# A change to a kernel

A Trainium2 kernel in raw Bass. Each change is traced through the code before it is run; then its result is given, and at the end why.

## The inputs

From the reference program:

~~~python
D_MODEL = 1024
BATCH = 1
SEQ = 512
DEPTH = 1
ATTN_HEADS = 8
HEAD_DIM = 64
ATTN_WIDTH = ATTN_HEADS * HEAD_DIM
MOBA_BLOCK = 256
MOBA_TOPK = 3
MOBA_QCHUNK = 128
REL_BUCKETS = 32
REL_MAX_DISTANCE = 2048
GMLP_WIDTH = D_MODEL // 2
GMLP_GROUPS = 8
GMLP_GROUP_DIM = GMLP_WIDTH // GMLP_GROUPS
GMLP_CHUNK = 128
PEER_HEADS = 8
PEER_NKEYS = 128
PEER_EXPERTS = PEER_NKEYS * PEER_NKEYS
PEER_QDIM = 128
PEER_HALF = PEER_QDIM // 2
PEER_TOPK = 16
PEER_TOKCHUNK = 128
IN_WIDTH = 3 * ATTN_WIDTH + 2 * GMLP_WIDTH + 2 * D_MODEL
NORM_EPS = 1e-6
NEG_INF = -1e30
kernel_name = "hybrid_moba_gmlp_peer_block"
_drawn_inputs = setup_inputs
def setup_inputs(seed: int = 0) -> dict:
    key = jax.random.key(seed)
    ks = jax.random.split(key, 24)
    f32 = jnp.float32
    L = DEPTH
    def nrm(k, shape, scale):
        return jax.random.normal(k, shape, f32) * scale
    return {
        "x": nrm(ks[0], (BATCH, SEQ, D_MODEL), 1.0),
        "c": nrm(ks[1], (BATCH, D_MODEL), 1.0),
        "ada_w": nrm(ks[2], (L, D_MODEL, 6 * D_MODEL), 0.5 * D_MODEL ** -0.5),
        "ada_b": nrm(ks[3], (L, 6 * D_MODEL), 0.02),
        "pre_g1": 1.0 + nrm(ks[4], (L, D_MODEL), 0.02),
        "post_g1": 1.0 + nrm(ks[5], (L, D_MODEL), 0.02),
        "w_in": nrm(ks[6], (L, D_MODEL, IN_WIDTH), D_MODEL ** -0.5),
        "gmlp_ln_g": 1.0 + nrm(ks[7], (L, GMLP_WIDTH), 0.02),
        "gmlp_ln_b": nrm(ks[8], (L, GMLP_WIDTH), 0.02),
        "gmlp_w_s": nrm(ks[9], (L, GMLP_GROUPS, GMLP_CHUNK, GMLP_CHUNK), GMLP_CHUNK ** -0.5),
        "gmlp_b_s": 1.0 + nrm(ks[10], (L, GMLP_GROUPS, GMLP_CHUNK), 0.02),
        "rel_bias": nrm(ks[11], (REL_BUCKETS, ATTN_HEADS), 0.5),
        "w_branch_attn": nrm(ks[12], (L, ATTN_WIDTH, D_MODEL), ATTN_WIDTH ** -0.5),
        "w_branch_gmlp": nrm(ks[13], (L, GMLP_WIDTH, D_MODEL), GMLP_WIDTH ** -0.5),
        "w_out": nrm(ks[14], (L, D_MODEL, D_MODEL), D_MODEL ** -0.5),
        "pre_g2": 1.0 + nrm(ks[15], (L, D_MODEL), 0.02),
        "post_g2": 1.0 + nrm(ks[16], (L, D_MODEL), 0.02),
        "peer_w_query": nrm(ks[17], (L, D_MODEL, PEER_HEADS * PEER_QDIM), D_MODEL ** -0.5),
        "peer_sub_keys": nrm(ks[18], (L, 2, PEER_NKEYS, PEER_HALF), PEER_HALF ** -0.5),
        "peer_u": nrm(ks[19], (L, PEER_EXPERTS, D_MODEL), D_MODEL ** -0.5),
        "peer_v": nrm(ks[20], (L, PEER_EXPERTS, D_MODEL), D_MODEL ** -0.5),
    }
def setup_inputs(seed=0):
    import zlib
    import numpy as np
    out = dict(_drawn_inputs(seed))
    spreads = {}
    factors = {'gmlp_ln_g': 3.466, 'gmlp_ln_b': 3.648, 'gmlp_b_s': 2.87, 'post_g2': 8.0}
    for name, (base, spread) in spreads.items():
        noise = np.random.default_rng([zlib.crc32(name.encode()), seed]).standard_normal(out[name].shape)
        drawn = base * np.exp(spread * noise) if base else spread * noise
        out[name] = jnp.asarray(drawn.astype(out[name].dtype))
    for name, factor in factors.items():
        out[name] = (out[name] * factor).astype(out[name].dtype)
    return out
~~~

## The kernel

This version passes the check below. Parts that the changes do not touch are left out, as marked.

~~~python
from contextlib import ExitStack
import math
import numpy as np
import concourse.bass as bass
from concourse import mybir
P = 128
D = 1024
S = 512
NT = S // P
KD = D // P
HALF = 512
H, DH = 8, 64
AW = H * DH
GW = D // 2
G, GD = 8, 64
BUCKETS, MAX_DIST = 32, 2048
PH, NK, QD = 8, 128, 128
TOPK = 16
# ... lines 19 to 23 left out
U32 = mybir.dt.uint32
# ... lines 25 to 33 left out
GRP, XGRP = 4, 2
EXTRA = (1, 3)
PART = 3
ROWS = GRP + XGRP
DT = NT - 1
EX = P // 2
DS = DT * P - EX
STEP = 4
# ... lines 42 to 50 stand in the diff
    nf = np.maximum(n, exact).astype(np.float32)
    large = exact + (np.log(nf / np.float32(exact)) / np.float32(math.log(MAX_DIST / exact))
# ... lines 53 to 59 left out
def in_and_ada(n):
    jobs = [("in", n // 2, 2 * (n % 2) + i) for i in range(2)]
# ... lines 62 to 67 left out
    at = 4 + 2 * h if h < 4 else 8 + h
# ... lines 69 to 71 left out
JOBS = {}
for _names in (
# ... lines 74 to 81 left out
     + gates_behind(h) + [("pv", h)]],
# ... lines 83 to 95 stand in the diff
  u_exp, u_by_key, v_exp, hot, ident_in, anti_in, out):
    bias_dram = nc.dram_tensor("bias_scratch", [H, 2 * S], F32, kind="Internal").ap()
    ctx = ExitStack()
    with ctx:
        def sb(name, shape, dt=F32):
            return ctx.enter_context(nc.sbuf_tensor(name, shape, dt))
        def sem(name):
            return ctx.enter_context(nc.semaphore(name))
        base_byte = -(-nc.sbuf_base // 64) * 64
        def at(name, kb, shape, dt=F32):
            t = nc.alloc_sbuf_tensor_at(name, shape, dt, offset=base_byte + int(kb * 1024))
            return t[tuple(slice(None) for _ in shape)]
        xr = at("xr", 0, [P, NT, D])
# ... lines 109 to 117 left out
        nat = at("nat", 35.5, [P, NT, D])
        bias = at("bias", 35.5, [P, H, S])
# ... lines 120 to 125 left out
        kT = at("kT", 143.5, [P, NT, S])
# ... lines 127 to 134 left out
        gains = at("gains", 0, [P, 3, D])
        sums = at("sums", 12, [P, 2, HALF])
# ... lines 137 to 148 stand in the diff
        top = at("top", 171, [P, 2 * PH, TOPK])
        top_i = at("top_i", 172, [P, 2 * PH, TOPK], U32)
        best = at("best", 173, [P, PH, TOPK])
        shifted = at("shifted", 173.5, [P, 2, P])
# ... lines 153 to 163 stand in the diff
                    m[:, 1024:1280].rearrange("p (n k) -> p n k", n=2 * PH))
# ... lines 165 to 167 left out
        h2_hi = at("h2_hi", split_at, [P, KD, DS], F32R)
        h2_lo = at("h2_lo", split_at + 10, [P, KD, DS], F32R)
        picksT = at("picksT", 178.5, [P, 3, DS])
        h2x = at("h2x", 203.5, [P, D])
# ... lines 172 to 183 stand in the diff
        u_hi = at("u_hi", 137.5, [P, 2, KD, P], F32R)
        u_lo = at("u_lo", 145.5, [P, 2, KD, P], F32R)
# ... lines 186 to 190 left out
        u_rows = at("u_rows", 35.5, [P, ROWS, D])
        v_rows = at("v_rows", 59.5, [P, ROWS, D])
        acc_x = at("acc_x", 24, [P, D])
        fold = at("fold", 83.5, [P, 2, EX])
        y_out = at("y_out", 99.5, [P, DT, D])
# ... lines 196 to 210 left out
        one = cols(49)
        four_picks = small[:, 216:224].rearrange("p (a j) -> p a j", a=2)
# ... lines 213 to 223 left out
        banks = [ctx.enter_context(nc.psum_tensor(f"bank{i}", [P, HALF], F32)) for i in range(8)]
# ... lines 225 to 238 stand in the diff
        def multiplied(eng, *jobs):
            for b, n in last_of(jobs).items():
                eng.wait_ge(bank_full[b], n)
        def group(kind):
            return [j for j in JOBS if j[0] == kind]
        x_in = [sem(f"x_in{t}") for t in range(NT)]
# ... lines 245 to 257 left out
        merged, x_new, h2_ready, idx_ready = (sem(n) for n in ("merged", "x_new", "h2_ready", "idx_ready"))
        wq_in, expd_ready, h2_hi_done, h2_lo_done, picks_ready, hot1_act, hot2_pool, hots_dve, apart_done = (
            sem(n) for n in ("wq_in", "expd_ready", "h2_hi_done", "h2_lo_done", "picks_ready", "hot1_act",
                             "hot2_pool", "hots_dve", "apart_done"))
        w_full, w_staged, picks_copied = sem("w_full"), sem("w_staged"), sem("picks_copied")
        picked, merge_read, own_gelu_done = (
            sem(n) for n in ("picked", "merge_read", "own_gelu_done"))
        w_stored = [sem(f"w_stored{i}") for i in range(2)]
        w_slice = [sem(f"w_slice{i}") for i in range(len(SLICES))]
        u_raw_in, v_raw_in, w_row_in = ([sem(f"{n}{q}") for q in range(STEP)]
                                        for n in ("u_raw_in", "v_raw_in", "w_row_in"))
        u_hi_done, u_lo_done, v_hi_done, v_lo_done, a_full, gel_done, gated_done, g_hi_done, g_lo_done, v_done = (
# ... lines 270 to 277 stand in the diff
            for n in ("idx_u_set", "idx_v_set", "u_rows_in", "v_rows_in", "u_rows_used", "v_rows_used"))
        coef_tick, acc_tick = sem("coef_tick"), sem("acc_tick")
        chunks_summed, mods_ready = sem("chunks_summed"), sem("mods_ready")
# ... lines 281 to 287 stand in the diff
        def turn(j, q):
            return j // STEP + 1
# ... lines 290 to 315 left out
        def _(sp):
# ... lines 317 to 372 left out
                sp.dma_start(w_row[:, q], w_rows[b]).then_inc(w_row_in[q], 16)
# ... lines 374 to 399 stand in the diff
            def refill(n, q):
                b = n * STEP + q
# ... lines 402 to 410 left out
            for q in range(1, len(SLICES)):
                sp.wait_ge(w_slice[q], 16)
            with sp.Fori(1, N_STEP - 1) as n:
# ... lines 414 to 425 stand in the diff
            chain = [0]
# ... lines 427 to 430 left out
            def norm(k, t):
                pool.wait_ge(sq_ready, NORM_NO[k, t])
                link(pool.tensor_scalar(ms(k, t), sumsq(k, t), 1.0 / D, EPS, ALU.mult, ALU.add))
                pool.tensor_tensor(rstd(k, t), ms(k, t), mhalf, ALU.pow).then_inc(rstd_ready, 1)
# ... lines 435 to 450 left out
            for t in range(NT):
                pool.wait_ge(v_var, t + 1)
                link(pool.tensor_scalar(v_ms(t), mv(t)[:, 1:2], 1.0, EPS, ALU.mult, ALU.add))
# ... lines 454 to 464 stand in the diff
                pool.tensor_copy(ix[:, slots], idx_by[:, at_n, slots].rearrange("p o s -> p (o s)")).then_inc(ix_set[part], 1)
                pool.wait_ge(ix_set[part], n + 1)
                pool.nop().then_inc(pool_passed, 1)
                for s in range(part * PART, (part + 1) * PART):
                    pool.indirect_dma_start(out=rows[:, s], out_offset=None, in_=table,
                                            in_offset=bass.IndirectOffsetOnAxis(ap=ix[:, s:s + 1], axis=0))\
                        .then_inc(landed[part], 16)
            def gather_u(n, part):
# ... lines 473 to 479 stand in the diff
                    pool.nop().then_inc(pool_passed, 1)
                if not isinstance(n, int) or n:
                    pool.wait_ge(hot2_pool, n)
                    pool.nop().then_inc(pool_passed, 1)
                four = slice(token, token + 4) if isinstance(token, int) else bass.ds(token, 4)
                pool.tensor_copy(four_picks, picksT[:, 1:3, four]).then_inc(picks_copied, 1)
# ... lines 486 to 514 stand in the diff
                for part in range(2):
                    pool.wait_ge(u_rows_used[part], n + 1)
                    pool.nop().then_inc(pool_passed, 1)
                    gather_u(n + 1, part)
                for part in range(2):
                    pool.wait_ge(v_rows_used[part], n + 1)
# ... lines 521 to 528 left out
            for t in range(DT):
                pool.wait_ge(y_squared, 2 * t + 3)
                a, b = (y_sq[:, 2 * t + f:2 * t + f + 1] for f in range(2))
                link(pool.tensor_scalar(a, a, b, D * EPS, ALU.add, ALU.add))
                pool.tensor_tensor(y_rstd[:, t:t + 1], a, mhalf, ALU.pow).then_inc(y_normed, 1)
# ... lines 534 to 544 stand in the diff
                o = start(*job)
                for k, (a, b) in enumerate(pairs):
                    last = pe.matmul(o[:, :], a, b, start=(k == 0), stop=(k == len(pairs) - 1))
                full(last, *job)
            def transposes(job, blocks):
                o = start(*job)
                for k, a in enumerate(blocks):
                    last = pe.transpose(o[:, k * P:(k + 1) * P], a, ident[:, :])
                full(last, *job)
# ... lines 554 to 636 left out
            def mixer_out(t):
                stored(pe, ("mT", t, 0), ("mT", t, 1))
                for f in range(2):
                    product(("y", t, f), [(mT[:, k, t * P:(t + 1) * P], wo[f][:, k, :]) for k in range(KD)])
            mixer_out(0)
# ... lines 642 to 661 stand in the diff
                    for e in range(2):
# ... lines 663 to 705 stand in the diff
                    pe.wait_ge(gel_done, j - 1)
                o = banks[6 + r][:, 0:DS]
                for k in range(KD):
                    pe.matmul(o, u_hi[:, r, k], h2_hi[:, k], start=(k == 0), stop=False)
                    pe.matmul(o, u_hi[:, r, k], h2_lo[:, k], start=False, stop=False)
                    last = pe.matmul(o, u_lo[:, r, k], h2_hi[:, k], start=False, stop=(k == KD - 1))
# ... lines 712 to 757 left out
        def _(act):
            def quads(a, t, f):
                return a[:, 4 * f:4 * f + 4, t * P:(t + 1) * P]
            def four(o):
                return o[:, :].rearrange("p (k t) -> p k t", k=4)
# ... lines 763 to 835 left out
            def mixer_out(t):
                for f in range(2):
                    o = take(act, "y", t, f)
                    act.activation(nat[:, t, f * HALF:(f + 1) * HALF], o[:, :], ACT.Copy)\
                        .then_inc(free("y", t, f), 1)
                stored(act, ("y", t, 0), ("y", t, 1))
            sq = [NT]
            def squares_of(k, t, a, spare):
                act.wait_ge(sq_ready, sq[0])
                act.activation(spare, a, ACT.Square, accum_out=sumsq(k, t)).then_inc(sq_ready, 1)
                sq[0] += 1
            def gates_exp(t):
                act.wait_ge(picked, t + 1)
                act.activation(expd[t], shifted[:, t % 2], ACT.Exp).then_inc(expd_ready, 1)
            def x_squares(t):
                act.wait_ge(x_new, t + 1)
                squares_of(2, t, xr[:, t, :], junk2)
# ... lines 853 to 855 left out
            squares_of(1, 0, nat[:, 0, :], junk2)
            mixer_out(1)
# ... lines 858 to 872 stand in the diff
                    act.wait_ge(merge_read, 1)
                for q in range(4):
# ... lines 875 to 941 stand in the diff
            def u_high(j, q):
# ... lines 943 to 967 left out
            def own_gelu(n):
                act.wait_ge(u_rows_used[1], n + 1)
                act.activation(dots_gelu, dots, ACT.Gelu_apprx_tanh).then_inc(own_gelu_done, 1)
            u_high(0, 0)
            u_high(1, 1)
            v_high(0, 0)
            for q in range(STEP):
                block_step(q, q)
            own_gelu(0)
            with act.Fori(1, N_STEP - 1) as n:
                for q in range(STEP):
                    block_step(n * STEP + q, q)
                    if q == 1:
# ... lines 981 to 1002 left out
        def _(dve):
# ... lines 1004 to 1071 left out
            for q in range(4):
                o = take(dve, "mix", q)
                for e in range(2):
                    g = 2 * q + e
                    u = zu[:, :, g * GD:(g + 1) * GD]
                    ins = dve.scalar_tensor_tensor(u, o[:, e * 256:(e + 1) * 256].rearrange("p (n c) -> p n c", n=NT),
# ... lines 1078 to 1103 left out
            for t in range(NT):
                for f in range(2):
# ... lines 1106 to 1113 left out
                    dve.tensor_tensor(ga[:, t, cut], ga[:, t, cut], gg[:, t, cut], ALU.add).then_inc(merged, 1)
            dve.nop().then_inc(merge_read, 1)
            def x_step(t):
                dve.wait_ge(rstd_ready, NORM_NO[1, t])
                dve.wait_ge(x_in[t], 32)
# ... lines 1119 to 1125 stand in the diff
            ticks = [0]
            def tick(ins):
                ticks[0] += 1
                ins.then_inc(dve_tick, 1)
            def settled():
                dve.wait_ge(dve_tick, ticks[0])
            def pick(t):
                stored(dve, *[("sc", t, q) for q in range(4)])
                side = [scores[:, t % 2, n // 2, (n % 2) * NK:(n % 2 + 1) * NK] for n in range(2 * PH)]
                place, place_n, pair, top_f = places_of(t)
# ... lines 1136 to 1148 left out
                for i0, i1, nj in ((0, CORNER, TOPK), (CORNER, TOPK, CORNER)):
                    lo, n = (0, CORNER * TOPK) if i0 == 0 else (CORNER * TOPK, CANDS - CORNER * TOPK)
                    shape = [P, i1 - i0, nj]
                    for h in range(PH):
                        ins = dve.tensor_tensor(
# ... lines 1154 to 1217 left out
            def divide(t):
                dve.wait_ge(expd_ready, t + 1)
                heads = expd[t].rearrange("p (h k) -> p h k", h=PH)
                tick(dve.tensor_reduce(esum, heads, AX, ALU.add))
                settled()
                tick(dve.reciprocal(einv, esum))
                settled()
                dve.tensor_tensor(picks[t][:, 2, :].rearrange("p (h k) -> p h k", h=PH), heads,
                                  einv.unsqueeze(2).to_broadcast([P, PH, TOPK]), ALU.mult).then_inc(picks_ready, 1)
# ... lines 1227 to 1230 left out
            multiplied(dve, *group("mT"))
# ... lines 1232 to 1256 stand in the diff
                                               ALU.mult, ALU.add)
            tick(ins)
            settled()
# ... lines 1260 to 1266 stand in the diff
                    dve.wait_ge(w_full, m * 4 + (r - 3))
# ... lines 1268 to 1270 left out
                    for j in range(4 if r % 2 == 0 else 4 - POOL_ROWS):
                        token = bass.ds(m * 16 + (4 * r + j), 1)
# ... lines 1273 to 1282 stand in the diff
                dve.tensor_tensor(u_lo[:, r], u_raw[:, q], u_hi[:, r].bitcast(F32), ALU.subtract)\
# ... lines 1284 to 1302 left out
            def own(n, q):
                part = q % 2
                slots = range(part * PART, (part + 1) * PART)
                rows_in = 16 * PART
# ... lines 1307 to 1313 stand in the diff
                after_first = not isinstance(n, int) or n > 0
# ... lines 1315 to 1323 left out
                for s in slots:
# ... lines 1325 to 1337 left out
                    ins = dve.scalar_tensor_tensor(into, v_rows[:, s], coef[:, s:s + 1], into, ALU.mult, ALU.add)
                    ins.then_inc(v_rows_used[part] if s % PART == PART - 1 else acc_tick, 1)
# ... lines 1340 to 1357 stand in the diff
                    own(n, q)
# ... lines 1359 to 1363 left out
            dve.wait_ge(v_rows_used[1], N_STEP)
# ... lines 1365 to 1371 stand in the diff
                for f in range(2):
# ... lines 1373 to 1379 stand in the diff
    import concourse.bacc as bacc
    from concourse.bass_utils import run_bass_kernel_spmd
    a = np.asarray
    half = QD // 2
# ... lines 1384 to 1404 left out
~~~

## The check

Each version is built for the chip and then run in the instruction-level simulator with its race detector on. The run must end, and the outputs must be finite and agree with the reference within bounds. A version can fail by a data race, a semaphore race, a deadlock, NaN or inf, wrong values, a read of memory that it has not written, or a refusal by the build. The simulator fills memory that was never written with NaN and refuses most reads of bytes that still belong to an earlier tile.

## Change 1, to the kernel above

~~~diff
--- before.py
+++ after.py
@@ -42,9 +42,10 @@
 N_STEP = NK // STEP
 CORNER = 4
 CANDS = CORNER * TOPK + (TOPK - CORNER) * CORNER
-EARLY = 20
+EARLY = 32
+OWN, SPLIT = NT - 1, NT - 2
 POOL_ROWS = 2
-SLICES = [(0, 8), (8, 48), (48, 96), (96, NK)]
+SLICES = [(0, 8), (8, 64), (64, NK)]
 def bucket_onehot():
     n = (S - 1) - np.arange(2 * S)
     exact = BUCKETS // 2
@@ -83,13 +84,21 @@
     [(a, t, f) for t in range(NT) for f in range(2) for a in ("ba", "bg")],
     [("mT", t, f) for t in range(NT) for f in range(2)],
     [("y", t, f) for t in range(2) for f in range(2)],
-    [job for t in range(NT) for job in
+    [job for t in range(2) for job in
      [("h2T", t, f) for f in range(2)] + [("pq", t, f) for f in range(2)] + [("sc", t, q) for q in range(4)]
-     + [("y", t + 2, f) for f in range(2) if t + 2 < NT]],
-    [("kT", t) for t in range(1, NT)],
+     + [("y", t + 2, f) for f in range(2)]],
+    [("kT", 0)], [("h2T", t, f) for t in range(2, NT) for f in range(2)],
 ):
     for _n in _names:
         JOBS[_n] = len(JOBS)
+BESIDE = [job for t in range(2, NT) for job in [("pq", t, f) for f in range(2)] + [("sc", t, q) for q in range(4)]] \
+    + [("kT", t) for t in range(1, DT)]
+PLACES, _used = {}, [0] * 8
+for _job in list(JOBS) + BESIDE:
+    JOBS.setdefault(_job, len(JOBS))
+    _bank = JOBS[_job] % 8 if _job not in BESIDE else BESIDE.index(_job) % 6
+    PLACES[_job] = (_bank, _used[_bank])
+    _used[_bank] += 1
 NORMS = [(0, t) for t in range(NT)] + [(1, 0), (1, 1), (2, 0), (2, 1), (1, 2), (1, 3), (2, 2), (2, 3)]
 NORM_NO = {norm: n + 1 for n, norm in enumerate(NORMS)}
 def build(nc, x, c, ada_w, ada_b, rows_g, w_in, ln_gb, w_s, b_s, rel, w_branch, w_out, w_query, keys,
@@ -137,12 +146,12 @@
         ada_blk = at("ada_blk", 175.5, [P, 2, KD, HALF])
         gg = at("gg", 191.5, [P, NT, D])
         flipped = at("flipped", 159.5, [P, H, S])
-        h2_0 = at("h2_0", 20, [P, D])
+        h2_own = at("h2_own", 20, [P, D])
         pqT = at("pqT", 24, [P, PH, P])
         acc0 = at("acc0", 28, [P, D])
         skb = at("skb", 32, [P, 2 * NK])
         junk2 = at("junk2", 87.5, [P, D])
-        picks = [at(f"picks{t}", kb, [P, 3, P]) for t, kb in enumerate((175.5, 99.5, 101, 177))]
+        picks = [at(f"picks{t}", kb, [P, 3, P]) for t, kb in enumerate((99.5, 101, 177, 175.5))]
         h2T = at("h2T", 119.5, [P, KD, S])
         wq = at("wq", 135.5, [P, 2, KD, HALF])
         cands = at("cands", 167.5, [P, PH, CANDS])
@@ -153,11 +162,11 @@
         match = at("match", 28, [P, 4 * TOPK, TOPK])
         starts = at("starts", 102.5, [P, P])
         expd = [at(f"expd{e}", kb, [P, P]) for e, kb in enumerate((91.5, 103, 108.5, 109))]
-        h2 = at("h2", 175.5, [P, NT, D])
+        h2 = [at(f"h2_{t}", kb, [P, D]) for t, kb in enumerate((183.5, 187.5, 151.5))] + [h2_own]
         scores = at("scores", 191.5, [P, 2, PH, 2 * NK])
         early, late = (at(f"lists{e}", kb, [P, 1280]) for e, kb in enumerate((92, 103.5)))
         def places_of(t):
-            m = early if t < 2 else late
+            m = early if t == 0 else late
             return (m[:, 0:384].bitcast(U32).rearrange("p (n h k) -> p n h k", n=3, h=PH),
                     m[:, 384:768].rearrange("p (n h k) -> p n (h k)", n=3, h=PH),
                     m[:, 768:1024].rearrange("p (a s) -> p a s", a=2),
@@ -172,12 +181,13 @@
         idx_by = at("idx_by", 182.25, [P, NK // GRP, ROWS], U32)
         ex_picks = at("ex_picks", 183, [P, 2, EX])
         gate_by = at("gate_by", 175.5, [P, NK // GRP, ROWS])
-        apart = at("apart", 32, [P, 4, P])
+        apart = at("apart", 157.5, [P, 4, P])
+        first_hot2 = [at(f"first_hot2_{r}", kb, [P, 4, P]) for r, kb in enumerate((159.5, 161.5))]
         hot1 = [at(f"hot1_{r}", kb, [P, 4, P]) for r, kb in enumerate((163.5, 165.5, 167.5, 169.5))]
         hot2 = [at(f"hot2_{r}", kb, [P, 4, P]) for r, kb in enumerate((24, 26, 171.5, 32))]
         lane_i = at("lane_i", 174.5, [P, P], mybir.dt.int32)
         lane = at("lane", 175, [P, P])
-        staged = [at("staged0", 35.5, [P, NK, P]), at("staged1", 99.5, [P, NK, P])]
+        staged = [at("staged0", 35.5, [P, NK, P]), at("staged1", 99.5, [P, NK, P]), at("staged2", 67.5, [P, NK, EX])]
         u_raw = at("u_raw", 99.5, [P, STEP, KD, P])
         v_raw = at("v_raw", 115.5, [P, STEP, D])
         w_row = at("w_row", 131.5, [P, STEP, DS])
@@ -225,14 +235,14 @@
         bank_full = [sem(f"bank_full{i}") for i in range(8)]
         bank_free = [sem(f"bank_free{i}") for i in range(8)]
         def bank(*job):
-            return banks[JOBS[job] % 8]
+            return banks[PLACES[job][0]]
         def take(eng, *job):
-            eng.wait_ge(bank_full[JOBS[job] % 8], JOBS[job] // 8 + 1)
+            eng.wait_ge(bank_full[PLACES[job][0]], PLACES[job][1] + 1)
             return bank(*job)
         def free(*job):
-            return bank_free[JOBS[job] % 8]
+            return bank_free[PLACES[job][0]]
         def last_of(jobs):
-            return {n % 8: n // 8 + 1 for n in sorted(JOBS[job] for job in jobs)}
+            return {PLACES[job][0]: PLACES[job][1] + 1 for job in sorted(jobs, key=JOBS.get)}
         def stored(eng, *jobs):
             for b, n in last_of(jobs).items():
                 eng.wait_ge(bank_free[b], n)
@@ -270,8 +280,7 @@
             sem(n) for n in ("u_hi_done", "u_lo_done", "v_hi_done", "v_lo_done", "a_full", "gel_done",
                              "gated_done", "g_hi_done", "g_lo_done", "v_done"))
         y_full, y_squared, y_normed = sem("y_full"), sem("y_squared"), sem("y_normed")
-        h2x_out, h2x_in, ex_ready, ex_in, ex_placed = (
-            sem(n) for n in ("h2x_out", "h2x_in", "ex_ready", "ex_in", "ex_placed"))
+        h2x_in, ex_ready, ex_in, ex_placed = (sem(n) for n in ("h2x_in", "ex_ready", "ex_in", "ex_placed"))
         fold_ready, parts_copied, folded = sem("fold_ready"), sem("parts_copied"), sem("folded")
         idx_u_set, idx_v_set, u_rows_in, v_rows_in, u_rows_used, v_rows_used = (
             [sem(f"{n}{part}") for part in range(ROWS // PART)]
@@ -281,7 +290,6 @@
         out_ready, out_stored = sem("out_ready"), sem("out_stored")
         dve_tick, pool_passed, scores_read = sem("dve_tick"), sem("pool_passed"), sem("scores_read")
         w_dram = nc.dram_tensor("w_scratch", [P, NK, DS], F32, kind="Internal").ap()
-        h2x_dram = nc.dram_tensor("h2x_scratch", [EX, D], F32, kind="Internal").ap()
         DS_GROUPS = P // 4
         ALL_GROUPS = DS // 4
         v_rows_by = v_exp.rearrange("(i b) d -> b i d", b=NK)
@@ -374,26 +382,23 @@
             def store_gates(t, lo, hi, signal):
                 sp.wait_ge(w_staged, min(DS_GROUPS * (t + 1), ALL_GROUPS))
                 n = min(P, DS - t * P)
-                sp.dma_start(w_dram[:, lo:hi, t * P:t * P + n], staged[t % 2][:, lo:hi, 0:n]).then_inc(signal, 16)
-            sp.wait_ge(h2_ready, NT)
-            sp.dma_start(h2x_dram, h2[EX:P, NT - 1]).then_inc(h2x_out, 16)
-            sp.wait_ge(h2x_out, 16)
+                sp.dma_start(w_dram[:, lo:hi, t * P:t * P + n], staged[t][:, lo:hi, 0:n]).then_inc(signal, 16)
             sp.wait_ge(scores_read, NT)
             for half in range(2):
-                sp.dma_start(h2x[half * EX:(half + 1) * EX], h2x_dram).then_inc(h2x_in, 16)
-            sp.wait_ge(picks_ready, NT)
+                sp.dma_start(h2x[half * EX:(half + 1) * EX], h2[SPLIT][EX:P]).then_inc(h2x_in, 16)
+            sp.wait_ge(picks_ready, SPLIT + 1)
             sp.wait_ge(ex_ready, 1)
             for half in range(2):
                 rows, cut = slice(half * EX, (half + 1) * EX), slice(half * EX, (half + 1) * EX)
                 sp.dma_start(ex_picks[rows, 0], starts[EX:P, cut]).then_inc(ex_in, 16)
-                sp.dma_start(ex_picks[rows, 1], picks[NT - 1][EX:P, 2, cut]).then_inc(ex_in, 16)
+                sp.dma_start(ex_picks[rows, 1], picks[SPLIT][EX:P, 2, cut]).then_inc(ex_in, 16)
             store_gates(0, 0, NK, w_stored[0])
             store_gates(1, 0, NK, w_stored[1])
+            store_gates(2, *SLICES[0], w_slice[0])
             sp.wait_ge(w_stored[1], 16)
             for q in range(STEP):
                 load_experts(q, q)
             sp.wait_ge(w_stored[0], 16)
-            store_gates(2, *SLICES[0], w_slice[0])
             sp.wait_ge(w_slice[0], 16)
             for q in range(STEP):
                 load_gates(q, q)
@@ -414,12 +419,12 @@
                 for q in range(STEP):
                     refill(n, q)
             sp.wait_ge(out_ready, 1)
-            sp.dma_start(out[0, 0:P, :], acc0).then_inc(out_stored, 16)
+            sp.dma_start(out[0, OWN * P:(OWN + 1) * P, :], acc0).then_inc(out_stored, 16)
             for t in range(DT):
                 for f in range(2):
                     half = slice(f * HALF, (f + 1) * HALF)
                     sp.wait_ge(out_ready, 2 * t + f + 2)
-                    sp.dma_start(out[0, (t + 1) * P:(t + 2) * P, half], y_out[:, t, half]).then_inc(out_stored, 16)
+                    sp.dma_start(out[0, t * P:(t + 1) * P, half], y_out[:, t, half]).then_inc(out_stored, 16)
             sp.wait_ge(out_stored, 16 * (2 * DT + 1))
         @block.gpsimd
         def _(pool):
@@ -454,11 +459,13 @@
                 pool.tensor_tensor(v_rstd(t), v_ms(t), mhalf, ALU.pow).then_inc(v_rs, 1)
             multiplied(pool, *group("ba"))
             pool.dma_start(skb, keys).then_inc(keys_in, 16)
-            for k, t in NORMS[NT:3 * NT]:
+            for k, t in NORMS[NT:2 * NT]:
                 norm(k, t)
             pool.memset(one, 1.0).then_inc(pool_const, 1)
             link(pool.iota(lane_i, pattern=[[1, P]], base=0, channel_multiplier=0))
             pool.tensor_copy(lane, lane_i).then_inc(pool_const, 1)
+            for k, t in NORMS[2 * NT:3 * NT]:
+                norm(k, t)
             def gather(n, part, table, rows, ix, ix_set, landed):
                 slots = slice(part * PART, (part + 1) * PART)
                 at_n = slice(n, n + 1) if isinstance(n, int) else bass.ds(n, 1)
@@ -473,7 +480,7 @@
                 gather(n, part, u_exp, u_rows, idx_u, idx_u_set, u_rows_in)
             def gather_v(n, part):
                 gather(n, part, v_exp, v_rows, idx_v, idx_v_set, v_rows_in)
-            def gate_rows(n, g, r, token, some):
+            def gate_rows(n, g, to, token, some):
                 slots = 2 if len(some) == 4 else 4
                 if not isinstance(g, int) or g >= 2:
                     pool.wait_ge(w_full, g - (slots - 1))
@@ -486,29 +493,26 @@
                 pool.wait_ge(picks_copied, n + 1)
                 pool.nop().then_inc(pool_passed, 1)
                 for j in some:
-                    ins = pool.tensor_scalar(hot2[r][:, j], lane, four_picks[:, 0, j:j + 1], four_picks[:, 1, j:j + 1],
+                    ins = pool.tensor_scalar(to[:, j], lane, four_picks[:, 0, j:j + 1], four_picks[:, 1, j:j + 1],
                                              ALU.is_equal, ALU.mult)
                 ins.then_inc(hot2_pool, 1)
             pool.wait_ge(pool_const, 2)
-            stored(pool, ("kT", 1))
-            for g in range(2):
-                gate_rows(g, g, g, 4 * g, range(4))
-            with pool.Fori(1, EARLY // 2) as m:
-                for r in range(2):
-                    gate_rows(m * 2 + r, m * 2 + r, r, m * 8 + 4 * r, range(4))
-            stored(pool, ("kT", 2), ("kT", 3))
-            pool.wait_ge(hot1_act, EARLY)
+            stored(pool, ("kT", 0))
+            pool.wait_ge(h2_ready, NT)
+            for g in range(EARLY):
+                gate_rows(g, g, first_hot2[g % 2], 4 * g, range(4))
+            stored(pool, ("kT", 1), ("kT", 2))
             with pool.Fori(EARLY // 4, ALL_GROUPS // 4) as m:
-                for e in range(2):
-                    gate_rows(m * 2 + (EARLY // 2 + e), m * 4 + (2 * e + 1), 2 * e + 1, m * 16 + (8 * e + 4),
+                for n in range(2):
+                    gate_rows(m * 2 + (EARLY // 2 + n), m * 4 + (2 * n + 1), hot2[2 * n + 1], m * 16 + (8 * n + 4),
                               range(4 - POOL_ROWS, 4))
             multiplied(pool, *group("h2T"))
             pool.wait_ge(idx_ready, 1)
+            pool.wait_ge(w_stored[0], 16)
+            for part in range(2):
+                gather_u(0, part)
             pool.wait_ge(w_slice[0], 16)
             pool.wait_ge(w_slice[1], 16)
-            for part in range(2):
-                gather_u(0, part)
-            pool.wait_ge(w_slice[2], 16)
             for part in range(2):
                 gather_v(0, part)
             def next_rows(n):
@@ -534,11 +538,11 @@
         @block.tensor
         def _(pe):
             def start(*job):
-                if JOBS[job] >= 8:
-                    pe.wait_ge(free(*job), JOBS[job] // 8)
+                if PLACES[job][1]:
+                    pe.wait_ge(free(*job), PLACES[job][1])
                 return bank(*job)
             def full(last, *job):
-                last.then_inc(bank_full[JOBS[job] % 8], 1)
+                last.then_inc(bank_full[PLACES[job][0]], 1)
             def arrived(*block):
                 return landed(pe, *block)
             def product(job, pairs):
@@ -642,20 +646,19 @@
             mixer_out(1)
             pe.wait_ge(wq_in, 32)
             pe.wait_ge(keys_in, 16)
-            for t in range(NT):
-                cut = slice(t * P, (t + 1) * P)
+            def h2_across(t):
                 pe.wait_ge(h2_ready, t + 1)
                 for f in range(2):
-                    rows = h2_0 if t == 0 else h2[:, t]
-                    transposes(("h2T", t, f), [rows[:, (4 * f + k) * P:(4 * f + k + 1) * P] for k in range(4)])
-                stored(pe, ("h2T", t, 0), ("h2T", t, 1))
-                for f in range(2):
-                    o = start("pq", t, f)
-                    for j in range(4):
-                        for k in range(KD):
-                            last = pe.matmul(o[:, j * P:(j + 1) * P], wq[:, f, k, j * P:(j + 1) * P], h2T[:, k, cut],
-                                             start=(k == 0), stop=(k == KD - 1))
+                    transposes(("h2T", t, f), [h2[t][:, (4 * f + k) * P:(4 * f + k + 1) * P] for k in range(4)])
+            def query(t, n):
+                f, j = n // 4, n % 4
+                o = start("pq", t, f) if j == 0 else bank("pq", t, f)
+                for k in range(KD):
+                    last = pe.matmul(o[:, j * P:(j + 1) * P], wq[:, f, k, j * P:(j + 1) * P],
+                                     h2T[:, k, t * P:(t + 1) * P], start=(k == 0), stop=(k == KD - 1))
+                if j == 3:
                     full(last, "pq", t, f)
+            def match_keys(t):
                 stored(pe, ("pq", t, 0), ("pq", t, 1))
                 for q in range(4):
                     o = start("sc", t, q)
@@ -663,43 +666,50 @@
                         last = pe.matmul(o[:, e * 256:(e + 1) * 256], pqT[:, 2 * q + e, :], skb,
                                          start=True, stop=True)
                     full(last, "sc", t, q)
-                if t + 2 < NT:
-                    mixer_out(t + 2)
             def picks_across(t):
                 pe.wait_ge(picks_ready, t + 1)
                 transposes(("kT", t), [picks[t][:, a, :] for a in range(3)])
-            picks_across(1)
-            stored(pe, *[j for j in JOBS if JOBS[j] >= JOBS["kT", 1] - 7 and j not in (("kT", 2), ("kT", 3))])
-            def spread(g, place, share):
-                r = place % 2
-                if share is None:
-                    pe.wait_ge(hot1_act, g + 1)
-                    pe.wait_ge(hot2_pool, g + 1)
-                else:
-                    pe.wait_ge(hots_dve, g - (EARLY - 1))
-                    if r == 1:
-                        pe.wait_ge(hot2_pool, share + 1)
+            for t in range(2):
+                h2_across(t)
+                stored(pe, ("h2T", t, 0), ("h2T", t, 1))
+                for n in range(PH):
+                    query(t, n)
+                match_keys(t)
+                mixer_out(t + 2)
+            picks_across(0)
+            h2_across(2)
+            h2_across(3)
+            stored(pe, *[j for j in JOBS if j not in BESIDE and JOBS[j] >= JOBS["h2T", 3, 1] - 7])
+            def spread(g, place, ones, gates):
                 if isinstance(g, int):
                     if g >= 2:
                         pe.wait_ge(w_staged, g - 1)
                 else:
                     pe.wait_ge(w_staged, g - 1)
                 for j in range(4):
-                    last = pe.matmul(banks[6 + r][:, j * P:(j + 1) * P], hot1[place][:, j], hot2[place][:, j],
+                    last = pe.matmul(banks[6 + place % 2][:, j * P:(j + 1) * P], ones[:, j], gates[:, j],
                                      start=True, stop=True)
                 last.then_inc(w_full, 1)
-            for g in range(2):
-                spread(g, g, None)
-            with pe.Fori(1, EARLY // 2) as m:
-                for r in range(2):
-                    spread(m * 2 + r, r, None)
+            for g in range(EARLY):
+                pe.wait_ge(hot1_act, g + 1)
+                pe.wait_ge(hot2_pool, g + 1)
+                spread(g, g, hot1[g % 2], first_hot2[g % 2])
+                t, n = 2 + g // (PH + 1), g % (PH + 1)
+                if t < NT:
+                    if n < PH:
+                        query(t, n)
+                    else:
+                        match_keys(t)
             pe.wait_ge(w_staged, EARLY)
+            picks_across(1)
             picks_across(2)
-            picks_across(3)
-            stored(pe, ("kT", 2), ("kT", 3))
+            stored(pe, ("kT", 1), ("kT", 2))
             with pe.Fori(EARLY // 4, ALL_GROUPS // 4) as m:
                 for q in range(4):
-                    spread(m * 4 + q, q, m * 2 + (EARLY // 2 + q // 2))
+                    pe.wait_ge(hots_dve, m * 4 + (q - (EARLY - 1)))
+                    if q % 2 == 1:
+                        pe.wait_ge(hot2_pool, m * 2 + (EARLY // 2 + q // 2 + 1))
+                    spread(m * 4 + q, q, hot1[q], hot2[q])
             def first(j, r):
                 pe.wait_ge(u_lo_done, j + 1)
                 if not isinstance(j, int) or j >= 2:
@@ -858,15 +868,16 @@
             squares_of(1, 1, nat[:, 1, :], junk2)
             x_squares(0)
             x_squares(1)
-            for t in range(NT):
+            def h2_across(t):
                 for f in range(2):
                     o = take(act, "h2T", t, f)
                     act.activation(quads(h2T, t, f), four(o), ACT.Copy).then_inc(free("h2T", t, f), 1)
-                if t:
+            def query(t, f):
+                if t and f == 0:
                     multiplied(act, *[("sc", t - 1, q) for q in range(4)])
-                for f in range(2):
-                    o = take(act, "pq", t, f)
-                    act.activation(pqT[:, 4 * f:4 * f + 4, :], four(o), ACT.Copy).then_inc(free("pq", t, f), 1)
+                o = take(act, "pq", t, f)
+                act.activation(pqT[:, 4 * f:4 * f + 4, :], four(o), ACT.Copy).then_inc(free("pq", t, f), 1)
+            def match_keys(t):
                 if t >= 2:
                     act.wait_ge(scores_read, t - 1)
                 else:
@@ -875,67 +886,77 @@
                     o = take(act, "sc", t, q)
                     act.activation(scores[:, t % 2, 2 * q:2 * q + 2, :], o[:, :].rearrange("p (e k) -> p e k", e=2),
                                    ACT.Copy).then_inc(free("sc", t, q), 1)
-                if t + 2 < NT:
-                    mixer_out(t + 2)
-                    squares_of(1, t + 2, nat[:, t + 2, :], junk2)
-                if t in (1, 2):
-                    gates_exp(t - 1)
-                if 2 <= t + 1 < NT:
-                    x_squares(t + 1)
             def picks_across(t):
                 o = take(act, "kT", t)
-                n = min(P, DS - (t - 1) * P)
-                act.activation(picksT[:, :, (t - 1) * P:(t - 1) * P + n],
-                               o[:, 0:3 * P].rearrange("p (a t) -> p a t", a=3)[:, :, 0:n], ACT.Copy).then_inc(free("kT", t), 1)
+                n = min(P, DS - t * P)
+                act.activation(picksT[:, :, t * P:t * P + n],
+                               o[:, 0:3 * P].rearrange("p (a t) -> p a t", a=3)[:, :, 0:n], ACT.Copy)\
+                    .then_inc(free("kT", t), 1)
+            for t in range(2):
+                h2_across(t)
+                query(t, 0)
+                query(t, 1)
+                match_keys(t)
+                mixer_out(t + 2)
+                squares_of(1, t + 2, nat[:, t + 2, :], junk2)
+            x_squares(2)
+            gates_exp(0)
+            x_squares(3)
+            picks_across(0)
+            h2_across(2)
+            h2_across(3)
             def stage(g, r, t, at_token):
                 act.wait_ge(w_full, g + 1)
                 o = banks[6 + r][:, :].rearrange("p (t b) -> p b t", t=4)
                 tokens = slice(at_token, at_token + 4) if isinstance(at_token, int) else bass.ds(at_token, 4)
-                act.activation(staged[t % 2][:, :, tokens], o, ACT.Copy).then_inc(w_staged, 1)
+                act.activation(staged[t][:, :, tokens], o, ACT.Copy).then_inc(w_staged, 1)
             def stages(t, lo, hi):
                 with act.Fori(lo, hi) as m:
                     for r in range(2):
                         stage(m * 2 + (t * DS_GROUPS + r), r, t, m * 8 + 4 * r)
-            def first_hots(g, r, token):
-                if not isinstance(g, int) or g >= 2:
+            def first_hots(g):
+                r = g % 2
+                if g >= 2:
                     act.wait_ge(w_full, g - 1)
-                if not isinstance(g, int) or g >= 1:
+                if g >= 1:
                     act.wait_ge(hot1_act, g)
                 for j in range(4):
-                    at_t = slice(token + j, token + j + 1) if isinstance(token, int) else bass.ds(token + j, 1)
+                    at_t = slice(4 * g + j, 4 * g + j + 1)
                     ins = act.activation(apart[:, j], lane, ACT.Abs, bias=picksT[:, 0, at_t], scale=-1.0)
                 ins.then_inc(apart_done, 1)
                 act.wait_ge(apart_done, g + 1)
                 act.activation(hot1[r], apart, ACT.Relu, bias=one, scale=-1.0).then_inc(hot1_act, 1)
-            def hots_and_stages(lo, hi):
-                with act.Fori(lo, hi) as m:
-                    for r in range(2):
-                        stage(m * 2 + (r - 2), r, 0, m * 8 + (4 * r - 8))
-                        first_hots(m * 2 + r, r, m * 8 + 4 * r)
-            picks_across(1)
             act.wait_ge(h2_ready, NT)
             act.wait_ge(sq_ready, sq[0])
             multiplied(act, *group("y"))
             act.wait_ge(pool_const, 2)
-            multiplied(act, *group("sc"))
-            stored(act, ("kT", 1))
-            first_hots(0, 0, 0)
-            first_hots(1, 1, 4)
-            hots_and_stages(1, EARLY // 4)
-            gates_exp(2)
-            multiplied(act, *group("h2T"))
-            act.wait_ge(h2x_out, 16)
-            act.activation(h2_hi, h2T[:, :, P:P + DS], ACT.Copy).then_inc(h2_hi_done, 1)
-            hots_and_stages(EARLY // 4, EARLY // 2)
-            for r in range(2):
-                stage(EARLY - 2 + r, r, 0, 4 * (EARLY - 2 + r))
+            stored(act, ("kT", 0))
+            first_hots(0)
+            first_hots(1)
+            for g in range(EARLY):
+                stage(g, g % 2, 0, 4 * g)
+                if g + 2 < EARLY:
+                    first_hots(g + 2)
+                t, n = 2 + g // (PH + 1), g % (PH + 1)
+                if t < NT and n in (3, 7):
+                    query(t, n // 4)
+                elif t < NT and n == PH:
+                    match_keys(t)
+                if g == 14:
+                    gates_exp(1)
+                if g == 26:
+                    gates_exp(2)
+                    multiplied(act, *group("h2T"))
+                    act.wait_ge(scores_read, SPLIT + 1)
+                    act.activation(h2_hi, h2T[:, :, 0:DS], ACT.Copy).then_inc(h2_hi_done, 1)
             gates_exp(3)
+            picks_across(1)
             picks_across(2)
-            picks_across(3)
-            stages(0, EARLY // 2, DS_GROUPS // 2)
+            act.wait_ge(picks_ready, NT)
             act.wait_ge(h2_lo_done, 1)
-            multiplied(act, ("kT", 2), *group("pq"))
+            act.wait_ge(h2x_in, 32)
             act.wait_ge(ex_in, 64)
+            multiplied(act, ("kT", 1), *group("pq"))
             stages(1, 0, DS_GROUPS // 2)
             act.wait_ge(w_stored[0], 16)
             stages(2, 0, (ALL_GROUPS - 2 * DS_GROUPS) // 2)
@@ -1119,7 +1140,7 @@
                 link(dve.scalar_tensor_tensor(nat[:, t, :], nat[:, t, :], rstd(1, t), mod(2), ALU.mult, ALU.mult))
                 dve.tensor_tensor(xr[:, t, :], xr[:, t, :], nat[:, t, :], ALU.add).then_inc(x_new, 1)
             def h2_step(t):
-                rows = h2_0 if t == 0 else h2[:, t]
+                rows = h2[t]
                 dve.wait_ge(rstd_ready, NORM_NO[2, t])
                 link(dve.scalar_tensor_tensor(rows, xr[:, t, :], rstd(2, t), mod(4), ALU.mult, ALU.mult))
                 dve.tensor_tensor(rows, rows, mod(3), ALU.add).then_inc(h2_ready, 1)
@@ -1232,25 +1253,26 @@
             dve.wait_ge(h2_ready, 2)
             tick(dve.tensor_copy(iota_f, iota_i))
             pick(0)
+            x_step(2)
+            x_step(3)
             divide(0)
-            for t in range(2, NT):
-                x_step(t)
-                h2_step(t)
-                pick(t - 1)
-                if t == 2:
-                    divide(1)
-            pick(NT - 1)
+            h2_step(2)
+            h2_step(3)
+            pick(1)
+            pick(2)
+            divide(1)
+            pick(3)
             divide(2)
+            tick(dve.scalar_tensor_tensor(starts.bitcast(U32), picks[SPLIT][:, 0, :], float(NK), picks[SPLIT][:, 1, :],
+                                          ALU.mult, ALU.add))
+            settled()
+            dve.nop().then_inc(ex_ready, 1)
             dve.wait_ge(h2_hi_done, 1)
-            dve.tensor_tensor(h2_lo, h2T[:, :, P:P + DS], h2_hi.bitcast(F32), ALU.subtract).then_inc(h2_lo_done, 1)
+            dve.tensor_tensor(h2_lo, h2T[:, :, 0:DS], h2_hi.bitcast(F32), ALU.subtract).then_inc(h2_lo_done, 1)
             divide(3)
             link(dve.memset(acc0, 0.0))
             dve.wait_ge(picks_ready, NT)
-            tick(dve.scalar_tensor_tensor(starts.bitcast(U32), picks[NT - 1][:, 0, :], float(NK), picks[NT - 1][:, 1, :],
-                                          ALU.mult, ALU.add))
-            settled()
-            dve.nop().then_inc(ex_ready, 1)
-            by_four = [a.rearrange("p (n s) -> p n s", s=GRP) for a in (picks[0][:, 0], picks[0][:, 1], picks[0][:, 2])]
+            by_four = [picks[OWN][:, a].rearrange("p (n s) -> p n s", s=GRP) for a in range(3)]
             mine = (slice(0, 3, 2), slice(0, 2)), (slice(4, 6), slice(2, 4))
             for to, of in mine:
                 ins = dve.scalar_tensor_tensor(idx_by[:, :, to], by_four[0][:, :, of], float(NK), by_four[1][:, :, of],
@@ -1260,7 +1282,11 @@
             for to, of in mine:
                 ins = dve.tensor_copy(gate_by[:, :, to], by_four[2][:, :, of])
             ins.then_inc(ex_placed, 1)
-            stored(dve, ("kT", 2), ("kT", 3))
+            dve.wait_ge(ex_in, 64)
+            by_two = [ex_picks[:, a].rearrange("p (n s) -> p n s", s=XGRP) for a in range(2)]
+            dve.tensor_copy(gate_by[:, :, 1:4:2], by_two[1]).then_inc(ex_placed, 1)
+            dve.tensor_copy(idx_by[:, :, 1:4:2], by_two[0].bitcast(U32)).then_inc(idx_ready, 1)
+            stored(dve, ("kT", 1), ("kT", 2))
             dve.wait_ge(pool_const, 2)
             with dve.Fori(EARLY // 4, ALL_GROUPS // 4) as m:
                 for r in range(4):
@@ -1273,10 +1299,6 @@
                         ins = dve.tensor_scalar(hot2[r][:, j], lane, picksT[:, 1, token], picksT[:, 2, token],
                                                 ALU.is_equal, ALU.mult)
                     ins.then_inc(hots_dve, 1)
-            dve.wait_ge(ex_in, 64)
-            by_two = [ex_picks[:, a].rearrange("p (n s) -> p n s", s=XGRP) for a in range(2)]
-            dve.tensor_copy(gate_by[:, :, 1:4:2], by_two[1]).then_inc(ex_placed, 1)
-            dve.tensor_copy(idx_by[:, :, 1:4:2], by_two[0].bitcast(U32)).then_inc(idx_ready, 1)
             def u_low(j, q):
                 r = q % 2
                 dve.wait_ge(u_hi_done, j + 1)
@@ -1307,7 +1329,7 @@
                 if q < 2:
                     dve.wait_ge(u_rows_in[part], n * rows_in + rows_in)
                     for s in slots:
-                        ins = dve.scalar_tensor_tensor(u_rows[:, s], u_rows[:, s], 1.0, h2x if s in EXTRA else h2_0,
+                        ins = dve.scalar_tensor_tensor(u_rows[:, s], u_rows[:, s], 1.0, h2x if s in EXTRA else h2_own,
                                                        ALU.mult, ALU.mult, accum_out=dots[:, s:s + 1])
                     ins.then_inc(u_rows_used[part], 1)
                     return
@@ -1340,18 +1362,18 @@
             u_low(0, 0)
             u_low(1, 1)
             v_low(0, 0)
+            dve.wait_ge(h2x_in, 32)
+            dve.wait_ge(ex_placed, 2)
+            dve.wait_ge(w_full, ALL_GROUPS)
+            dve.memset(acc_x, 0.0).then_inc(ex_placed, 1)
             for q in range(STEP):
                 block_step(q, q)
+                own(0, q)
                 next_values(q, q)
-            dve.wait_ge(h2x_in, 32)
-            dve.wait_ge(ex_placed, 2)
-            dve.memset(acc_x, 0.0).then_inc(ex_placed, 1)
             dve.wait_ge(w_slice[len(SLICES) - 1], 16)
             two = ident.rearrange("p (t a) -> p t a", a=2)
             dve.tensor_tensor(fold[:, 0], two[:, :, 0], two[:, :, 1], ALU.add)
             dve.tensor_tensor(fold[:, 1], ident[:, 0:EX], ident[:, EX:P], ALU.add).then_inc(fold_ready, 1)
-            for q in range(STEP):
-                own(0, q)
             with dve.Fori(1, N_STEP - 1) as n:
                 for q in range(STEP):
                     block_step(n * STEP + q, q)
@@ -1365,7 +1387,7 @@
             dve.wait_ge(y_normed, 1)
             r = y_rstd[:, DT:DT + 1]
             link(dve.scalar_tensor_tensor(acc0, acc0, r, gate2, ALU.mult, ALU.mult))
-            dve.tensor_tensor(acc0, xr[:, 0, :], acc0, ALU.add).then_inc(out_ready, 1)
+            dve.tensor_tensor(acc0, xr[:, OWN, :], acc0, ALU.add).then_inc(out_ready, 1)
             for t in range(DT):
                 r = y_rstd[:, t:t + 1]
                 dve.wait_ge(y_normed, t + 2)
@@ -1373,7 +1395,7 @@
                     half = slice(f * HALF, (f + 1) * HALF)
                     link(dve.scalar_tensor_tensor(y_out[:, t, half], y_bank(t, f), r, gate2[:, half],
                                                   ALU.mult, ALU.mult))
-                    dve.tensor_tensor(y_out[:, t, half], xr[:, t + 1, half], y_out[:, t, half], ALU.add)\
+                    dve.tensor_tensor(y_out[:, t, half], xr[:, t, half], y_out[:, t, half], ALU.add)\
                         .then_inc(out_ready, 1)
 def kernel(x, c, ada_w, ada_b, pre_g1, post_g1, w_in, gmlp_ln_g, gmlp_ln_b, gmlp_w_s, gmlp_b_s, rel_bias,
            w_branch_attn, w_branch_gmlp, w_out, pre_g2, post_g2, peer_w_query, peer_sub_keys, peer_u, peer_v):
~~~

### Trace

1. Hunks in order.
- Constants: `EARLY = 32`, `OWN, SPLIT = 3, 2`, three `SLICES`.
- Job table: `PLACES` gives each job a bank and turn. `BESIDE` jobs use banks 0-5.
- SBUF: `h2_own` at 20; `h2` at 183.5, 187.5, 151.5 and 20; `picks` permuted; `apart` moved to 157.5; new `first_hot2` at 159.5 and 161.5; new `staged2` at 67.5. `places_of` uses `early` for t = 0 only.
- Semaphores: `h2x_out` and the DRAM scratch are removed.
- SP: `h2x` loads straight from `h2[SPLIT]`; stores use `staged[t]`; the out rows change.
- Pool: norms are split around the iota; the first 32 gate groups write `first_hot2`; gathers start earlier.
- PE: queries of tiles 2 and 3 are interleaved with `spread(g)` for g < 32; `picks_across` is reordered.
- ACT: the same interleaving; waits on `group("sc")` and `h2x_out` go.
- DVE: picks, divides, `starts` and the extra-row work are reordered; `own(0, q)` moves into the first block loop.

2. Banks and turns. `BESIDE` holds pq2 (indices 0, 1), sc2 (2-5), pq3 (6, 7), sc3 (8-11), kT1 (12), kT2 (13). Modulo 6 these give banks 0, 1, 2-5, 0, 1, 2-5, 0, 1. PE issues them in that order, so turns rise with issue. Banks 6 and 7 belong to `spread`; `stored(pe, ...)` over jobs not in `BESIDE` drains the last eight main jobs first. `start` waits on `free` when the turn is nonzero. The counts match.

3. Can PE, ACT and DVE wait in a ring? DVE `divide(0)` needs `gates_exp(0)`, which ACT issues after `x_squares(2)`. That needs x_new = 3 from `x_step(2)`, which precedes `divide(0)`. `x_squares(3)` needs `x_step(3)`, also earlier. PE `picks_across(0)` needs picks_ready = 1, and both mixer outputs are issued before it. ACT `match_keys(3)` at g = 17 needs scores_read = 2 from `pick(1)`, which needs only sc1. `gates_exp(1)` at g = 14 needs picked = 2. `gates_exp(2)` at g = 26 needs `pick(2)`, whose sc2 ACT stored at g = 8. `divide(1)` sits after `pick(2)` and its exponent comes at g = 14. No ring appears in the printed lines.

4. Token sizes. DS = 3·128 − 64 = 320, ALL_GROUPS = 80. The early groups cover tokens 0 to 127 of `picksT`, filled by `picks_across(0)`. The late loop is m = 8 to 19, g = 32 to 79; Pool's late share starts at n = 16 with hot2_pool = 32, and at m = 8, q = 1 PE asks for 8·2 + 16 + 0 + 1 = 33. That is the first late signal. `hots_dve` is asked for 32 − 31 = 1. These agree.

5. `staged0` spans 35.5 to 99.5, over `early` (92-97) and `expd0` (91.5-92). Only t = 0 uses those now, and `divide(0)` precedes `picks_across(0)`, which ACT's `stage(0)` follows. `picks0` lies at 99.5, in `staged1`, not `staged0`. `staged2` at 67.5 is 128·64·4 bytes = 32 KiB, ending at 99.5, inside `staged0`; ACT waits `w_stored[0] >= 16` before stages(2). Closed by that wait.

6. `h2x` at 203.5 overlaps the upper half of `scores`. The load waits `scores_read >= NT`. It reads `h2[SPLIT]` directly; h2_ready is implied because scores of tile 3 need it.

7. What occupies 151.5 to 167.5? The line `wq = at("wq", 135.5, [P, 2, KD, HALF])` is unchanged, with the default F32. It takes 2·8·512·4 = 32768 bytes, so it runs from 135.5 to 167.5, exactly up to `cands` at 167.5. Its half f = 1 is 151.5 to 167.5, with k at 151.5 + 2k. The new placements fall on it:
- `h2[2]` 151.5-155.5: k = 0 and 1.
- `apart` 157.5-159.5: k = 3.
- `first_hot2` 159.5-163.5: k = 4 and 5.
- `hot1[0]`, `hot1[1]` 163.5-167.5: k = 6 and 7.

8. Is `wq` dead by then? Before the change, `hot1` was written after `multiplied(act, *group("sc"))`, that is after every query. That line is removed. In the new PE loop `query(t, n)` for t = 2 runs at g = 0 to 7 and for t = 3 at g = 9 to 16, with `f, j = n // 4, n % 4`, and it reads `wq[:, f, k, j * P:(j + 1) * P]` for all k. For n = 4 to 7 this is f = 1. So the half is still live.

9. Trace g = 4. PE waits hot1_act ≥ 5, runs `spread(4)`, which increments w_full to 5, then `query(2, 4)`, reading `wq[:, 1, 3]` and `wq[:, 1, 6]`. ACT's `stage(4)` waits w_full ≥ 5, then issues `first_hots(6)`: its waits are w_full ≥ 5 and hot1_act ≥ 6. It writes `apart` (k = 3) and then `hot1[0]` (k = 6). Nothing makes ACT wait for `query(2, 4)`, because that query signals only through the bank at j = 3. Pool's group 6 likewise writes `first_hot2[0]` over k = 4 after w_full ≥ 5. The Trainium skill's overview says engines run in parallel and are ordered only by semaphores, so both are unordered write against read.

10. The `h2[2]` overwrite is ordered: DVE's `h2_step(2)` depends on ACT's `x_squares(2)`, after sc1, so queries of tiles 0 and 1 have finished. PE then waits h2_ready for tile 2. The later read of `wq[:, 1, 0]` therefore gets h2 values: wrong results, but no race by itself. The same read could be seen as stale data of another tensor.

11. Remaining places, briefly. `split_at` is in a left-out line, so `h2_hi` is not judged. `own(0, q)` follows the waits on `h2x_in`, `ex_placed` and the `acc_x` memset, and `u_rows_in` guards the rows.

12. The overlap is unconditional: no schedule keeps f = 1 of `wq` intact through `query(2, 4)`. Values would be wrong even without a detector, but the detector should first meet the unordered ACT and Pool writes against PE's reads of `wq` in the early loop. The forecast is a data race, with wrong values the next most likely report.

Verdict before the run: it fails with a data race (chance of passing: 4 in 100).

### Result

The version read memory that it had not written, or went out of bounds.

~~~text
RuntimeError: Attempt to read data for sbuf tensor wq_90 (id: 47) accessed memory that's potentially conflicting with
  - h2_2_104 (line 115, 
~~~

## Trying a fix

Steps 7, 8 and 10 found it: `wq_90` (id 47) is read after `h2_2_104`, placed at 151.5, overwrote `wq[:, 1, 0:2]`. Step 7's other overlaps, `apart`, `first_hot2`, `hot1[0:2]`, need moving too.

~~~diff
--- before.py
+++ after.py
@@ -163,5 +163,5 @@
         starts = at("starts", 102.5, [P, P])
         expd = [at(f"expd{e}", kb, [P, P]) for e, kb in enumerate((91.5, 103, 108.5, 109))]
-        h2 = [at(f"h2_{t}", kb, [P, D]) for t, kb in enumerate((183.5, 187.5, 151.5))] + [h2_own]
+        h2 = [at(f"h2_{t}", kb, [P, D]) for t, kb in enumerate((183.5, 187.5, 183.5))] + [h2_own]
         scores = at("scores", 191.5, [P, 2, PH, 2 * NK])
         early, late = (at(f"lists{e}", kb, [P, 1280]) for e, kb in enumerate((92, 103.5)))
@@ -182,6 +182,7 @@
         ex_picks = at("ex_picks", 183, [P, 2, EX])
         gate_by = at("gate_by", 175.5, [P, NK // GRP, ROWS])
-        apart = at("apart", 157.5, [P, 4, P])
-        first_hot2 = [at(f"first_hot2_{r}", kb, [P, 4, P]) for r, kb in enumerate((159.5, 161.5))]
+        apart = at("apart", 113.5, [P, 4, P])
+        first_hot1 = [at(f"first_hot1_{r}", kb, [P, 4, P]) for r, kb in enumerate((187.5, 189.5))]
+        first_hot2 = [at(f"first_hot2_{r}", kb, [P, 4, P]) for r, kb in enumerate((109.5, 111.5))]
         hot1 = [at(f"hot1_{r}", kb, [P, 4, P]) for r, kb in enumerate((163.5, 165.5, 167.5, 169.5))]
         hot2 = [at(f"hot2_{r}", kb, [P, 4, P]) for r, kb in enumerate((24, 26, 171.5, 32))]
@@ -694,5 +695,5 @@
                 pe.wait_ge(hot1_act, g + 1)
                 pe.wait_ge(hot2_pool, g + 1)
-                spread(g, g, hot1[g % 2], first_hot2[g % 2])
+                spread(g, g, first_hot1[g % 2], first_hot2[g % 2])
                 t, n = 2 + g // (PH + 1), g % (PH + 1)
                 if t < NT:
@@ -926,5 +927,5 @@
                 ins.then_inc(apart_done, 1)
                 act.wait_ge(apart_done, g + 1)
-                act.activation(hot1[r], apart, ACT.Relu, bias=one, scale=-1.0).then_inc(hot1_act, 1)
+                act.activation(first_hot1[r], apart, ACT.Relu, bias=one, scale=-1.0).then_inc(hot1_act, 1)
             act.wait_ge(h2_ready, NT)
             act.wait_ge(sq_ready, sq[0])
@@ -947,7 +948,8 @@
                 if g == 26:
                     gates_exp(2)
-                    multiplied(act, *group("h2T"))
-                    act.wait_ge(scores_read, SPLIT + 1)
-                    act.activation(h2_hi, h2T[:, :, 0:DS], ACT.Copy).then_inc(h2_hi_done, 1)
+            multiplied(act, *group("h2T"))
+            act.wait_ge(scores_read, SPLIT + 1)
+            act.wait_ge(h2x_in, 32)
+            act.activation(h2_hi, h2T[:, :, 0:DS], ACT.Copy).then_inc(h2_hi_done, 1)
             gates_exp(3)
             picks_across(1)
~~~

Nothing printed overwrites `wq` before its last query. `h2[2]` reuses `h2[0]` after its transposes; `first_hot1` reuses `h2[1]`. `h2_hi`, likely at 183.5, now waits for the last early spread and `h2x_in`. The 6 KiB from 109.5 is written only after `h2_ready >= NT`. Left-out placements there and a race elsewhere in the reordered change are the main risks. Chance of passing: 62 in 100.

The patched version deadlocked.

~~~text
DeadlockException: Deadlock detected!
simulate(): machine quiescent with 6 timeline(s) still parked — deadlock:
  Core 0: DVE waits for ACT, ACT waits for DVE.
  The program has branches, so an instruction said to be still to come may never run.
  Core 0: DVE is stuck at I-6178 (TensorTensor, kernel.py:1344): own_gelu_done (Sem174) is 0 and must be >= 1. ACT I-4239 (Activation, kernel.py:993) would add 1, but comes 4 instructions after I-4233, where ACT is stuck; 2 more instructions would add to it.
  Core 0: ACT is stuck at I-4233 (EventSemaphore, just before kernel.py:988): gated_done (Sem198) is 3 and must be >= 4. DVE I-6190 (TensorTensor, kernel.py:1318) would add 1, but comes 7 instructions after I-6178, where DVE is stuck; 8 more instructions would add to it.
[cut]
~~~

### A second try, on top of the first

The `wq` fault is gone; a ring that it hid now shows. Change 1 moved `own(0, q)` into the first block loop. DVE has raised `gated_done` to 3 and, in `own(0, 2)`, waits for `own_gelu_done` 1. ACT's `own_gelu(0)` would raise it, but follows all four first calls of `block_step`. In the fourth, ACT waits for `gated_done` 4, which DVE raises only in its own fourth `block_step`, after `own(0, 2)`. The remedy is to issue `own_gelu(0)` after ACT's second block: `own(0, 1)` already supplies its `u_rows_used[1]`, and DVE reaches that without the gelu. ACT's later loop has an `if q == 1:`, likely for this very call. Delaying DVE's `own` calls would undo the change.

~~~diff
--- before.py
+++ after.py
@@ -997,5 +997,6 @@
             for q in range(STEP):
                 block_step(q, q)
-            own_gelu(0)
+                if q == 1:
+                    own_gelu(0)
             with act.Fori(1, N_STEP - 1) as n:
                 for q in range(STEP):
~~~

ACT completes block 1 from DVE's work: `block_step(1, 1)` precedes `own(0, 1)`, which frees the gelu; `own(0, 2)` then proceeds. Counts are unchanged. Risk remains in left-out bodies: `next_values` now follows `own`, and row gathers, gate slices or refills could close another ring or race. The printed bounds fit: 64 rows of `staged2` end at 83.5, where `v_rows` ends. Chance of passing: 74 in 100.

The patched version passed the check.

The check confirms that `wq` is intact for its queries and that the ring is open. No run tested a buffer's move alone, and the patched version was not run on a chip. The patch cures both faults. It gives up the overlap of the `h2_hi` copy with the early loop's last groups. Delaying DVE's `own` calls would have taken back that one reordering, not the whole change as the second try said. "likely at 183.5" and "likely for this very call" were guesses at left-out lines.

## Why change 1 failed

The deciding rule for the first fault is the check's refusal to read bytes that belong to another tile, even where the overwrite is ordered. By the code a chip would be harmed (not run): these weights are overwritten before use. Before change 1, `h2` began at 175.5, above `wq`, and ACT's `multiplied(act, *group("sc"))` held the first write of `hot1` until every query was done.

The second fault falls under another rule: an engine issues in program order, so a signal placed behind a wait never comes if that wait can be met only after the signal has arrived. Before change 1, DVE called `own(0, q)` only after all four first block steps, which matched ACT's `own_gelu(0)` after its four.

The trace in hindsight. Steps 7 and 10 reached the first cause; step 12 misranked it. It says "the detector should first meet the unordered ACT and Pool writes", but step 10 had already shown the `h2[2]` write to be ordered before the read. An ordered overwrite is no race, and the check lists reading another tile's bytes as its own failure. `query` runs k upward, so k = 0 (`h2_2`) is read before k = 3 to 7.

Step 9 passed over that the PE's wait for `hot1_act` at 5 before `query(2, 4)` puts groups 0 to 4 in `apart` and `hot1` already, again foreign bytes in order. The race it names, `first_hots(6)` and Pool group 6 against that query, follows from the printed waits but was not what the run reported; the patched version lacks it, since those buffers left `wq` and `hot1` is kept for the late loop.

Steps 3 and 11 missed the ring. Step 3 looked for rings only up to the early loop, and step 11 followed the waits in front of `own(0, q)` without pairing its calls with ACT's `own_gelu(0)`. Both call sites are printed; the waits on `own_gelu_done` and `gated_done` stand in left-out lines and came to light in the run's message.

Step 4's "n = 16" is false: at m = 8 the first late call passes `gate_rows` 8·2 + 16 + 0 = 32, which is what matches hot2_pool = 32. Step 7 lists `hot1` among the new placements, but its line is unchanged; only its writes became earlier relative to the queries.

To carry over. When a change moves a tensor's reads later, such as the `wq` queries here, compare its full byte range with every buffer placed there whose writes are not ordered after the new last read. An overwrite ordered before the read is, for most reads, a foreign-bytes fault and no race; an unordered one is a race. When a call moves into an earlier loop on one engine, such as `own(0, q)`, check that no signal it waits for stands on the partner engine behind a wait that only later work of the first engine can meet.
